# A change to a kernel

A Trainium2 kernel in raw Bass. Each change is traced through the code before it is run; then its result is given, and at the end why.

## The inputs

From the reference program:

~~~python
D_MODEL = 1024
BATCH = 1
SEQ = 512
DEPTH = 1
GRID_W = 64
CTX_LEN = 256
D_MIX = D_MODEL
RET_DIM = 64
RET_WIDTH = D_MIX // 2
RET_HEADS = RET_WIDTH // RET_DIM
RWKV_DIM = 64
RWKV_WIDTH = D_MIX - RET_WIDTH
RWKV_HEADS = RWKV_WIDTH // RWKV_DIM
DECAY_LORA = 64
ICLR_LORA = 64
GATE_LORA = 128
CHUNK = 128
CONV_W = 3
N_EXPERTS = 16
EC_CAPACITY = 2
D_EXPERT = D_MODEL
ROPE_BASE = 10000.0
NORM_EPS = 1e-6
RWKV_GN_EPS = 64e-5
RET_COLS = 5 * RET_WIDTH
RWKV_SPLITS = (RWKV_WIDTH, RWKV_WIDTH, RWKV_WIDTH, DECAY_LORA, DECAY_LORA, ICLR_LORA, GATE_LORA, GATE_LORA)
RWKV_COLS = sum(RWKV_SPLITS)
D_IN = RET_COLS + RWKV_COLS
DEPTH_2 = 2
N_MIXERS = 3
HEAD_DIM = 64
EPS = 1e-6
NEG_INF = -1e30
A_HEADS = D_MODEL // HEAD_DIM
A_WINDOWS = (128, 512, 2048)
A_DILATIONS = (1, 4, 16)
A_GROUPS = len(A_WINDOWS)
ROPE_THETA = 500000.0
ROPE_DIMS = HEAD_DIM // 4
B_CONV_WIDTH = 3
C_Q_HEADS = D_MODEL // HEAD_DIM
C_KV_HEADS = 4
C_THETA = 10000.0
Q_BLOCK = 128
D_FF = 4 * D_MODEL
def setup_inputs(seed=0):
    out = dict(first_inputs(seed))
    for name, value in second_inputs(seed + 1).items():
        if name != "x":
            out[name + "_2"] = value
    return out
def setup_inputs(seed=0):
    import zlib
    import numpy as np
    out = dict(_drawn_inputs(seed))
    spreads = {}
    factors = {'rwkv_lnx_b': 8.0,
     'norm1_2': 2.787,
     'a_q_gain_2': 8.0,
     'a_k_gain_2': 8.0,
     'norm2_2': 3.792}
    for name, (base, spread) in spreads.items():
        noise = np.random.default_rng([zlib.crc32(name.encode()), seed]).standard_normal(out[name].shape)
        drawn = base * np.exp(spread * noise) if base else spread * noise
        out[name] = __import__('jax').numpy.asarray(drawn.astype(out[name].dtype))
    for name, factor in factors.items():
        out[name] = (out[name] * factor).astype(out[name].dtype)
    return out
~~~

## The kernel

This version passes the check below. Parts that the changes do not touch are left out, as marked.

~~~python
from contextlib import ExitStack
import numpy as np
import concourse.bass as bass
from concourse import mybir
F32 = mybir.dt.float32
F32R = mybir.dt.float32r
U32 = mybir.dt.uint32
ALU = mybir.AluOpType
ACT = mybir.ActivationFunctionType
AX = mybir.AxisListType.X
P = 128
D = 1024
KD = D // P
T = 512
TC = 256
TA = T + TC
NT = T // P
NTC = TC // P
HD = 64
# ... lines 20 to 39 left out
class Buffers:
    pass
class Tally:
    def __init__(self, sem):
        self.sem, self.n = sem, 0
# ... lines 45 to 48 left out
    def mark(self, ins):
        self.n += 1
        ins.then_inc(self.sem, 1)
    def settle(self, eng):
        eng.wait_ge(self.sem, self.n)
# ... lines 54 to 58 left out
        self.slot, self.before = [], []
# ... lines 60 to 99 left out
    def load_until(self, sp, n):
        while self.loaded < len(self.panels) and self.before[self.loaded] < n and self.slot[self.loaded] < self.usable:
            p, s = self.loaded, self.slot[self.loaded]
            if self.before[p] >= 0:
                sp.wait_ge(self.used, self.before[p] + 1)
            for src, c in self.panels[p]:
                if c is None:
                    sp.dma_start(self.slots[s], src).then_inc(self.full[s], 16)
                    continue
                w = src.shape[1]
                sp.dma_start(self.view(self.slots[s], p)[:, :, c:c + w],
                             src.rearrange("(k p) n -> p k n", p=P)).then_inc(self.full[s], 16)
            self.loaded += 1
    def round_until(self, act, n):
        while self.rounded < len(self.split) and self.split[self.rounded] < n:
            q = self.rounded
            p = self.split[q]
            act.wait_ge(self.full[self.slot[p]], self.landed[p])
            if q >= 2:
                act.wait_ge(self.used, self.split[q - 2] + 1)
            self.nc.scalar.copy(self.view(self.hi[:, q % 2], p, True),
                                self.view(self.slots[self.slot[p]], p, True)).then_inc(self.hi_ready, 1)
            self.rounded += 1
    def reduce_until(self, pool, n):
        while self.reduced < len(self.split) and self.split[self.reduced] < n:
            q = self.reduced
            p = self.split[q]
            s = self.slot[p]
            pool.wait_ge(self.hi_ready, q + 1)
            self.nc.gpsimd.tensor_tensor(self.view(self.lo[:, s], p, True), self.view(self.slots[s], p, True),
                                         self.view(self.hi[:, q % 2], p, True).bitcast(F32), ALU.subtract).then_inc(self.lo_ready, 1)
            self.reduced += 1
# ... lines 132 to 148 left out
def dense_behind(nc, dst, left, right, ready, stop=KD):
# ... lines 150 to 160 left out
def consts():
# ... lines 162 to 167 left out
    low = [np.zeros((P, 2, CH), f) for _ in range(9)]
# ... lines 169 to 191 left out
    near = np.zeros((P, RET_H, 2, P))
# ... lines 193 to 242 left out
def front(nc, g, a, h_all, h_hi, h_lo):
    sem, st = g.sem, g.stream
    p0, n_panel = st.taken, 2 * D // PW
# ... lines 246 to 257 left out
    rooted = sem("pre_mix_root_ready")
# ... lines 259 to 264 left out
    step = Tally(sem("front_steps"))
# ... lines 266 to 269 left out
        for name, k, _ in group:
# ... lines 271 to 274 left out
    with ExitStack() as tmp, nc.Block() as block:
# ... lines 276 to 282 left out
        ms, rt, rs = (sb("pre_mix_" + n, [P, n_tile]) for n in ("ms", "rt", "rs"))
# ... lines 284 to 292 left out
        def _(sp):
            st.load_until(sp, p0 + n_panel)
        @block.gpsimd
        def _(pool):
            nc.gpsimd.memset(raw[:], EPS).then_inc(padded, 1)
            nc.gpsimd.memset(g.ones[:], 1.0)
            pool.wait_ge(scale_ready, 1)
            st.reduce_until(pool, p0 + n_panel + 1)
            for k in range(0, KD, 2):
                pool.wait_ge(rounded, k + 1)
                nc.gpsimd.tensor_tensor(h_lo[:, k, lat], h_all[:, k, lat], h_hi[:, k, lat].bitcast(F32), ALU.subtract)
            for k in range(KD):
                pool.wait_ge(rounded, KD + k + 1)
                nc.gpsimd.tensor_tensor(h_lo[:, k, ctx], h_all[:, k, ctx], h_hi[:, k, ctx].bitcast(F32), ALU.subtract)
        @block.scalar
        def _(act):
# ... lines 309 to 335 left out
            for k in range(KD + 1):
                if k < KD:
                    act.wait_ge(turned, KD + k + 1)
                    nc.scalar.activation(h_all[:, k, ctx], acc[(KD + k) % 3][:, 0:TC], ACT.Identity, scale=g.mix_scale[:, k, 1:2],
                                         bias=g.mod[:, k, 1:2]).then_inc(ctx_written, 1)
# ... lines 341 to 418 left out
class TokenNorm:
    def __init__(self, nc, g, tmp, name, x, banks, gain, permuted, out=None, shift=None, hi=None, lo=None, xn=None, junk=None):
        sb = lambda n, s: tmp.enter_context(nc.sbuf_tensor(name + n, s, F32))
        self.nc, self.g, self.x, self.banks, self.gain, self.shift = nc, g, x, banks, gain, shift
# ... lines 423 to 425 left out
        self.squared = g.sem(name + "_squares")
        self.rooted = g.sem(name + "_root_ready")
# ... lines 428 to 431 left out
        self.step = Tally(g.sem(name + "_steps"))
        self.junk = sb("_sq", [P, 2, D]) if junk is None else junk
        self.xn = sb("_xn", [P, NT, 2, D // 2]) if xn is None else xn
        self.ms, self.rt, self.rs = (sb(n, [P, NT]) for n in ("_ms", "_rt", "_rs"))
# ... lines 436 to 443 left out
    def scale(self, dve, j):
# ... lines 445 to 472 left out
    def lower(self, dve, k):
# ... lines 474 to 477 left out
        else:
            dve.wait_ge(self.rounded, k + 1)
            ins = self.nc.vector.scalar_tensor_tensor(self.lo[:, k], src, self.gain(k), self.hi[:, k].bitcast(F32), ALU.mult, ALU.subtract)
        ins.then_inc(self.written, 1)
class PostNorm:
    def __init__(self, nc, g, tmp, name, col, y, row, banks):
        sb = lambda n, s: tmp.enter_context(nc.sbuf_tensor(name + n, s, F32))
        self.nc, self.g, self.col, self.y, self.row, self.banks = nc, g, col, y, row, banks
# ... lines 486 to 488 left out
        self.squared = g.sem(name + "_squares")
        self.taken = g.sem(name + "_taken")
        self.meaned = g.sem(name + "_mean_ready")
        self.rooted = g.sem(name + "_root_ready")
        self.step = Tally(g.sem(name + "_steps"))
        self.diag = sb("_diag", [P, KD, P])
        self.junk = sb("_sq", [P, 2, 512])
        self.ms = sb("_ms", [P, NT, 2])
        self.rt, self.rs = (sb(n, [P, NT]) for n in ("_rt", "_rs"))
# ... lines 498 to 539 left out
def retention_inputs(nc, g, hT, q_tok, k_tok, v_tok, gates, rope, loads):
    sem, st = g.sem, g.stream
    p0 = st.taken
# ... lines 543 to 547 left out
    step = Tally(sem("ret_rope_steps"))
    with ExitStack() as tmp, nc.Block() as block:
# ... lines 550 to 555 left out
        def _(sp):
            for dst, src in loads:
                sp.dma_start(dst, src).then_inc(tables_loaded, 16)
            st.load_until(sp, p0 + n_panel)
# ... lines 560 to 595 left out
        def _(dve):
            for x, (dst, nt) in enumerate(parts):
                for i in range(nt):
                    if i + 1 < nt:
                        dve.wait_ge(filled, base[x] - x + i + 1)
                    else:
                        dve.wait_ge(st.used, p0 + 2 * x + 2)
                    nc.vector.tensor_copy(dst[:, i, :], acc[(base[x] + i) % 8][:]).then_inc(emptied, 1)
                if x == 0:
                    dve.wait_ge(tables_loaded, 16 * len(loads))
                if x < 2:
                    dve.wait_ge(emptied, base[x + 1])
                    rotate(dve, q_tok if x == 0 else k_tok[:, NTC:, :])
        @block.gpsimd
        def _(pool):
            st.reduce_until(pool, p0 + n_panel)
        @block.scalar
        def _(act):
            st.round_until(act, p0 + 8)
            for n in range(6, n_panel):
                act.wait_ge(st.used, p0 + n + 1)
                st.round_until(act, min(p0 + n + 3, p0 + n_panel))
                for h in range(2):
                    last = nc.scalar.activation(gates[:, 2 * (n - 6) + h, :], acc[2 * (n % 4) + h][:], ACT.Silu)
                last.then_inc(gated, 1)
def retention_states(nc, g, q_tok, k_tok, v_tok, qT, kT, S, fade, hop):
    sem = g.sem
# ... lines 623 to 625 left out
    summed = sem("ret_chunk_sums")
    step = Tally(sem("ret_state_steps"))
    n_chunk = NTC + NT
    jobs = [(x, hp) for hp in range(4) for x in "qk"]
    with ExitStack() as tmp, nc.Block() as block:
        vd = [tmp.enter_context(nc.sbuf_tensor(f"ret_vd{i}", [P, RET_H, 2, HD], F32)) for i in range(3)]
        acc = [tmp.enter_context(nc.psum_tensor(f"ret_t{i}", [P, 4, P], F32)) for i in range(2)]
        sums = [tmp.enter_context(nc.psum_tensor(f"ret_h{c}", [P, 4, 2, HD], F32)) for c in range(n_chunk)]
        @block.tensor
        def _(pe):
# ... lines 636 to 643 left out
            for c in range(n_chunk):
# ... lines 645 to 653 left out
                last.then_inc(summed, 1)
        @block.scalar
        def _(act):
            for n, (x, hp) in enumerate(jobs):
                act.wait_ge(turned, n + 1)
                src = acc[n % 2][:].rearrange("p t c -> p (t c)")
                if x == "q":
                    ins = nc.scalar.activation(qT[:, hp, :], src, ACT.Copy, scale=HD ** -0.5)
                else:
                    ins = nc.scalar.copy(kT[:, hp, :], src)
                ins.then_inc(written, 1)
        @block.vector
        def _(dve):
            V = nc.vector
            far = hop[:].unsqueeze(2).to_broadcast([P, 4, HD])
            def scale(c):
                if c >= 3:
                    dve.wait_ge(summed, c - 2)
# ... lines 672 to 675 left out
            def begin(d, t, first, then):
                dve.wait_ge(summed, max(first, then) + 1)
                step.link(dve, V.tensor_tensor(S[:, d, :, t], sums[first][:, :, d], far, ALU.mult))
                step.link(dve, V.tensor_tensor(S[:, d, :, t], S[:, d, :, t], sums[then][:, :, d], ALU.add))
            def move(d, t, before, c):
                dve.wait_ge(summed, c + 1)
                step.link(dve, V.tensor_tensor(S[:, d, :, t], S[:, d, :, before], far, ALU.mult))
                step.link(dve, V.tensor_tensor(S[:, d, :, t], S[:, d, :, t], sums[c][:, :, d], ALU.add))
            for c in range(4):
                scale(c)
            begin(0, 0, 0, 1)
            scale(4)
            begin(1, NT - 1, 1, 0)
            scale(5)
            for t in range(1, NT):
# ... lines 691 to 697 stand in the diff
    reached = sem("ret_queries_scaled")
    applied = sem("ret_applied")
    squared = sem("ret_squared")
    summed = sem("ret_sums_ready")
# ... lines 702 to 823 stand in the diff
    w = [x[0:n] for x in conv_taps(g, idx)]
    for src, t0, ln in parts:
        step.mark(nc.vector.tensor_scalar(out[0:n, t0:t0 + ln], src[0:n], w[1], None, ALU.mult))
    step.settle(dve)
    for src, t0, ln in parts:
        d = out[0:n, t0 + 1:t0 + ln]
        step.mark(nc.vector.scalar_tensor_tensor(d, src[0:n, 0:ln - 1], w[0], d, ALU.mult, ALU.add))
    step.settle(dve)
    for src, t0, ln in parts:
# ... lines 833 to 839 stand in the diff
    step = Tally(sem("rw_conv_steps"))
    tables_loaded = sem("rw_tables_loaded")
    low_active = sem("rw_decay_input_active")
    keyed = sem("rw_keys_values_projected")
    low_taps, pair_taps = 18, 15
    banks = [(5, 0, 1, 2), (3, 4, 5, 0), (1, 2, 3, 4), (5, 0, 1, 2)]
    convolved = [(0, 6, 12, 12), (15, 18, 30, 30), (30, 33, 45, 45), (45, 48, 60, 60)]
    with ExitStack() as tmp, nc.Block() as block:
        acc = [tmp.enter_context(nc.psum_tensor(f"rw_in{i}", [P, T], F32)) for i in range(6)]
        prep_banks = [tmp.enter_context(nc.psum_tensor(f"rw0_p{i}", [P, T], F32)) for i in range(2)]
# ... lines 850 to 855 stand in the diff
            sp.wait_ge(tables_loaded, 16 * len(loads))
        @block.tensor
# ... lines 858 to 870 stand in the diff
                free = convolved[hp]
                w = st.take_split(pe)
                if hp:
                    pe.wait_ge(step.sem, free[0])
                project(v[:], w, slice(0, P), lat)
                if hp == 1:
                    prep.decay(pe, 1)
# ... lines 878 to 888 left out
                project(kv[:, 0:TC], w, slice(P, 2 * P), ctx).then_inc(keyed, 1)
                pe.wait_ge(step.sem, free[3])
                project(r[:], w, slice(0, P), lat).then_inc(st.used, 1)
# ... lines 892 to 900 stand in the diff
            dve.wait_ge(st.used, p0 + 2)
            for d in range(2):
                conv(nc, dve, step, g, 14 + d, low.gl[:, d], [(acc[3 + d][:], 0, T)])
            def pair(hp):
                v, kv, k, r = (acc[i] for i in banks[hp])
                dve.wait_ge(keyed, hp + 1)
                conv(nc, dve, step, g, 4 + hp, rkv[hp].k, [(k[:], TC, T), (kv[:, 0:TC], 0, TC)])
# ... lines 908 to 911 left out
            dve.wait_ge(tables_loaded, 16 * len(loads))
# ... lines 913 to 921 left out
                prep.scale_rows(dve, d)
                prep.carries(dve, d)
            pair(2)
# ... lines 925 to 930 stand in the diff
            st.reduce_until(pool, p0 + 9)
            prep.scale_keys(pool, 1)
            prep.scale_normed(pool, 1)
# ... lines 934 to 939 stand in the diff
            act.wait_ge(step.sem, low_taps)
            nc.scalar.activation(low.gl[:], low.gl[:], ACT.Sigmoid)
            st.round_until(act, p0 + 6)
            prep.sigmoid(act, 0)
            prep.sigmoid(act, 1)
            st.round_until(act, p0 + 7)
# ... lines 946 to 952 left out
class RwkvPrep:
    def __init__(self, nc, g, hp, f, low, par, restart, temps, banks):
        nm = f"rw{hp}_"
        self.nc, self.g, self.hp, self.f, self.low, self.par, self.restart = nc, g, hp, f, low, par, restart
        self.banks = banks
# ... lines 958 to 963 left out
        self.logged = g.sem(nm + "norm_logged")
# ... lines 965 to 971 left out
        self.step = Tally(g.sem(nm + "prep_steps"))
# ... lines 973 to 976 left out
        self.sq = temp(6)
# ... lines 978 to 980 left out
    def decay(self, pe, d):
        e = slice(64 * d, 64 * (d + 1))
        x, y = self.banks[d]
        if d and self.shared:
            pe.wait_ge(self.sig_done, d)
        w = self.par.w2[e, self.hc]
        self.nc.tensor.matmul(x[:], w, self.low.wl[e, self.lat], start=True, stop=True)
        self.nc.tensor.matmul(y[:, 0:TC], w, self.low.wl[e, self.ctx], start=True, stop=True).then_inc(self.low_done, 1)
    def gate(self, pe):
# ... lines 990 to 994 left out
        self.nc.tensor.matmul(y[:, 0:TC], w, self.low.al[0:64, self.ctx], start=True, stop=True).then_inc(self.low_done, 1)
    def head_sums(self, pe):
# ... lines 997 to 1001 left out
        self.nc.tensor.matmul(y[:, 0:TC], self.g.headsum[:], self.sq[:, self.ctx], start=True, stop=True).then_inc(self.sums_done, 1)
    def bonus_sums(self, pe):
# ... lines 1004 to 1006 left out
        self.nc.tensor.matmul(self.banks[0][0][:], self.g.headsum[:], self.f.terms, start=True, stop=True).then_inc(self.sums_done, 1)
    def sigmoid(self, act, i):
        x, y = self.banks[i]
        dst = (self.sg + (self.ic,))[i]
        bias = self.col("w0", 4 * i + self.hp) if i < 2 else self.col("a0")
        act.wait_ge(self.low_done, i + 1)
        self.nc.scalar.activation(dst[:, self.lat], x[:], ACT.Sigmoid, bias=bias)
        self.nc.scalar.activation(dst[:, self.ctx], y[:, 0:TC], ACT.Sigmoid, bias=bias).then_inc(self.sig_done, 1)
    def root(self, act):
        act.wait_ge(self.bounded, 1)
        self.nc.scalar.activation(self.sq, self.sq, ACT.Ln).then_inc(self.logged, 1)
        act.wait_ge(self.logged, 1)
        self.nc.scalar.activation(self.sq, self.sq, ACT.Exp, scale=-0.5).then_inc(self.root_done, 1)
    def exps(self, act, d):
# ... lines 1021 to 1026 left out
        self.nc.scalar.activation(f.pn[:, d, :].unsqueeze(2), b3[:, :, mid:mid + 1], ACT.Exp, scale=DECAY).then_inc(self.exps_out, 1)
# ... lines 1028 to 1030 left out
        self.nc.scalar.activation(e1, e0, ACT.Exp, scale=DECAY).then_inc(self.exps_out, 1)
        self.nc.scalar.activation(e2, e2, ACT.Exp, scale=-DECAY).then_inc(self.exps_out, 1)
        act.wait_ge(self.exps_out, 4 * d + 2)
        self.nc.scalar.activation(e0, e0, ACT.Exp, scale=-DECAY).then_inc(self.exps_out, 1)
# ... lines 1035 to 1042 left out
    def squares(self, dve):
        V = self.nc.vector
        self.step.link(dve, V.tensor_scalar(self.kk, self.f.k, self.col("k_k"), None, ALU.mult))
        V.tensor_tensor(self.sq, self.kk, self.kk, ALU.mult).then_inc(self.sq_ready, 1)
    def bound(self, dve):
        V = self.nc.vector
# ... lines 1049 to 1051 left out
        V.tensor_scalar(self.sq[:, self.ctx], y[:, 0:TC], 1e-24, None, ALU.max).then_inc(self.bounded, 1)
    def accumulate(self, dve, d):
        V, sg, (e0, e1, e2) = self.nc.vector, self.sg[d], self.ex[d]
# ... lines 1055 to 1065 left out
        V, f = self.nc.vector, self.f
# ... lines 1067 to 1070 left out
    def norm_keys(self, dve):
        V = self.nc.vector
        dve.wait_ge(self.root_done, 1)
        V.tensor_tensor(self.kk, self.kk, self.sq, ALU.mult).then_inc(self.keys_normed, 1)
# ... lines 1075 to 1080 left out
        V, f, (e0, e1, e2) = self.nc.vector, self.f, self.ex[d]
# ... lines 1082 to 1086 left out
    def carries(self, dve, d):
        V, f = self.nc.vector, self.f
        NB = TA // CH
# ... lines 1090 to 1095 left out
class RwkvOut:
    def __init__(self, nc, g, hp, f, low, par, latT, banks):
        nm = f"rwo{hp}_"
        self.nc, self.g, self.hp, self.f, self.low, self.par, self.latT, self.banks = nc, g, hp, f, low, par, latT, banks
        self.shared = banks[1] is banks[0]
        self.g2_loaded = g.sem(nm + "g2_loaded")
        self.summed = g.sem(nm + "sums")
        self.centred = g.sem(nm + "centred")
        self.squared = g.sem(nm + "squared")
        self.square_summed = g.sem(nm + "square_sums")
        self.vared = g.sem(nm + "var_ready")
        self.logged = g.sem(nm + "logged")
        self.rooted = g.sem(nm + "rooted")
        self.gated = g.sem(nm + "gates")
        self.step = Tally(g.sem(nm + "steps"))
        self.y, self.sq = f.Y, f.R
# ... lines 1112 to 1114 left out
    def sums(self, pe, bonus_kept=None):
        if bonus_kept:
            pe.wait_ge(bonus_kept, 1)
        for d in range(2):
            self.nc.tensor.matmul(self.banks[0][d][:], self.g.headsum[:], self.y[:, d], start=True, stop=True).then_inc(self.summed, 1)
# ... lines 1120 to 1123 left out
    def gates(self, pe):
# ... lines 1125 to 1147 left out
    def finish(self, dve, i):
        V, step, d = self.nc.vector, self.step, i // 3
# ... lines 1150 to 1157 left out
        if i % 3 == 0:
            dve.wait_ge(self.rooted, d + 1)
            ins = V.scalar_tensor_tensor(y, y, self.col("lnx_w"), self.sq[:, d], ALU.mult, ALU.mult)
        elif i % 3 == 1:
            ins = V.scalar_tensor_tensor(y, y, self.col("lnx_b"), self.f.bonus, ALU.add, ALU.add)
        else:
            dve.wait_ge(self.gated, d + 1)
            ins = V.tensor_tensor(y, y, self.banks[2][d][:], ALU.mult)
# ... lines 1166 to 1169 left out
        self.nc, self.g, self.hp, self.rows = nc, g, hp, rows
        self.n_panel = D // PW
        self.p0 = g.stream.taken
        self.kept = g.sem(nm + "rows_kept")
        self.turned = g.sem(nm + "turned")
        self.step = Tally(g.sem(nm + "steps"))
# ... lines 1176 to 1200 left out
        V, g, hp, step = self.nc.vector, self.g, self.hp, self.step
# ... lines 1202 to 1210 left out
        elif hp in (0, 3):
            step.mark(V.tensor_tensor(g.post[:, hp // 3], g.mod[:, c0:c0 + KD, 0], gains(1 + 2 * (hp // 3)), ALU.mult))
def rwkv_scan(nc, g, hp, f, tri, prep_of, out_of, spare, mixed):
    sem = g.sem
# ... lines 1215 to 1225 left out
    step = Tally(sem(nm + "steps"))
    order = [list(range(NB)), list(range(NBC - 1, -1, -1)) + list(range(NB - 1, NBC - 1, -1))]
    states = [f"S{n}" for n in range(1, NB - 1)]
# ... lines 1229 to 1232 left out
    with ExitStack() as tmp, nc.Block() as block:
# ... lines 1234 to 1243 left out
        both = [carve(2 * NB).rearrange("p (s h) t -> p s h t", h=2) for _ in range(2)]
# ... lines 1245 to 1249 left out
        At, GT, H, Rp, S = M, both, AK, WV, E1
# ... lines 1251 to 1255 left out
        st, p0 = g.stream, g.stream.taken
# ... lines 1257 to 1261 left out
        head = lambda h: slice(HD * h, HD * (h + 1))
# ... lines 1263 to 1477 left out
        def _(sp):
            if out:
                out.load(sp)
            st.load_until(sp, p0 + mods.n_panel)
# ... lines 1482 to 1630 left out
    st = g.stream
    p0 = st.taken
# ... lines 1633 to 1636 left out
        def _(sp):
            out.load(sp)
            st.load_until(sp, p0 + 1)
        @block.gpsimd
        def _(pool):
            st.reduce_until(pool, p0 + 2)
        @block.tensor
        def _(pe):
            def tile(j):
                return dense_half(nc, begun[j][:], lambda a, k: part(a, k)[:, j * P:(j + 1) * P], lambda b, k: w[b][:, k, :], 0)
            out.sums(pe)
            w = st.take_split(pe)
            tile(0)
            out.square_sums(pe)
            tile(1)
            out.gates(pe)
            tile(2)
            tile(3).then_inc(st.used, 1)
        @block.scalar
        def _(act):
            out.squares(act)
            st.round_until(act, p0 + 2)
            out.root(act)
        @block.vector
        def _(dve):
            out.centre(dve)
            out.variance(dve)
            for i in range(7):
                out.finish(dve, i)
def project_rows(nc, g, name, part, x, norm_of, banks, begun=False, x_after=None, xn=None, junk=None):
    st = g.stream
    first = 1 if begun else 0
    p0 = st.taken - first
# ... lines 1670 to 1674 left out
        norm = norm_of(tmp, [b[:] for b in banks], xn=xn, junk=junk)
        @block.sync
        def _(sp):
            st.load_until(sp, p0 + n_panel)
        @block.tensor
        def _(pe):
            for n in range(first, n_panel):
                w = st.take_split(pe)
                for j in range(NT):
                    last = dense_half(nc, acc[NT * (n // 2) + j][:], lambda a, k: part(a, k)[:, j * P:(j + 1) * P],
                                      lambda b, k: w[b][:, k, :], n % 2)
                    if n % 2 and j + 1 < NT:
                        last.then_inc(filled, 1)
                last.then_inc(st.used, 1)
            pe.wait_ge(added, 1)
            norm.turn(pe)
        @block.scalar
        def _(act):
            st.round_until(act, p0 + n_panel + 1)
            for j in range(NT):
                norm.square(act, j)
                if j:
                    norm.root(act, j - 1)
            norm.root(act, NT - 1)
            for k in range(LEAD):
                norm.round(act, k)
        @block.gpsimd
        def _(pool):
            st.reduce_until(pool, p0 + n_panel + 1)
# ... lines 1704 to 1726 left out
    st = g.stream
    p0 = st.taken - 1
# ... lines 1729 to 1736 left out
        norm = norm_of(tmp, [b[:] for b in acc[0:4]])
# ... lines 1738 to 1740 left out
        def _(sp):
            for dst, src in x_loads:
                sp.dma_start(dst, src).then_inc(x_loaded, 16)
            for dst, src in loads:
                sp.dma_start(dst, src).then_inc(tables_loaded, 16)
            st.load_until(sp, p0 + n_panel)
            sp.wait_ge(tables_loaded, 16 * len(loads))
# ... lines 1748 to 1784 left out
        def _(pool):
            st.reduce_until(pool, p0 + n_panel)
# ... lines 1787 to 1808 left out
    sem = g.sem
# ... lines 1810 to 1825 left out
    step = Tally(sem("router_steps"))
# ... lines 1827 to 1838 left out
        logit, turn, both = bank[0], bank[1], bank[2:4]
        half = lambda b: b[:, 0:NT * E_N].rearrange("p (j e) -> p j e", j=NT)
        @block.sync
        def _(sp):
            g.stream.usable = SLOTS + 2
            g.stream.load_until(sp, g.stream.taken)
# ... lines 1845 to 1890 left out
        def _(act):
            def round_tokens(i):
                act.wait_ge(tok_turned, i + 1)
                nc.scalar.copy(by_row(h2[0], i), from_turn(i)).then_inc(tok_rounded, 1)
            for i in range(4):
                round_tokens(i)
            act.wait_ge(maxed, 1)
            nc.scalar.activation(aff[:], aff[:], ACT.Exp).then_inc(exps_ready, 1)
            for i in range(4, 2 * NT):
                round_tokens(i)
            for k in range(KD):
                act.wait_ge(gathered, k + 1)
                nc.scalar.copy(xsT[:, k, 0:512], bank[4 + k % 4][:]).then_inc(stored, 1)
# ... lines 1904 to 1970 left out
    sem, st = g.sem, g.stream
    p0 = st.taken
# ... lines 1973 to 1995 left out
        def _(sp):
            st.usable = g.spare_slots - 2
            st.load_until(sp, p0 + int(ends[-1]))
            sp.wait_ge(stepped, KD)
            st.usable = g.spare_slots
            st.load_until(sp, p0 + int(ends[-1]))
# ... lines 2002 to 2129 left out
    st = g.stream
    summed = g.sem("moe_summed")
    with ExitStack() as tmp, nc.Block() as block:
        acc = banks[4:8]
        norm = norm_of(tmp, [b[:] for b in banks])
# ... lines 2135 to 2152 left out
        def _(act):
            st.round_until(act, st.taken + 2)
            for j in range(NT):
                for h in range(2):
                    act.wait_ge(summed, 2 * j + h + 1)
                    post.square(act, j, h, acc[(2 * j + h) % 4][:])
                post.root(act, j)
                if j:
                    norm.root(act, j - 1)
                norm.square(act, j)
            norm.root(act, NT - 1)
            for k in range(LEAD):
                norm.round(act, k)
        @block.gpsimd
        def _(pool):
            st.reduce_until(pool, st.taken + 2)
# ... lines 2169 to 2199 left out
def dilated(nc, g, f, groups, acc, spill, tables, restore, moves, num, md, o_tok, o_hi, o_lo, others, ahead):
    sem, st = g.sem, g.stream
    p0 = st.taken
# ... lines 2203 to 2205 left out
    rooted = sem("a_root_ready")
    normed = sem("a_normed")
# ... lines 2208 to 2211 left out
    scored = sem("a_scored")
# ... lines 2213 to 2217 left out
    applied = sem("a_applied")
# ... lines 2219 to 2224 left out
    step = Tally(sem("a_steps"))
# ... lines 2226 to 2234 left out
        n, hp, i, s = units[u]
        return range(2 * i, 2 * i + 2) if is_near(n) else range(NT)
    with ExitStack() as tmp, nc.Block() as block:
        sc, tp = others[0:2], others[2]
# ... lines 2239 to 2244 left out
        low, den = md[:, :, :, 0], md[:, :, :, 1]
# ... lines 2246 to 2493 left out
        def _(pool):
            st.reduce_until(pool, p0 + 38)
        @block.vector
        def _(dve):
# ... lines 2498 to 2548 left out
            def rotate(i, h=slice(0, GH)):
                n = i // 2
                sq = groups[n].sq
# ... lines 2552 to 2701 left out
def mlp(nc, g, nm, yT, x, banks, ahead, norm_of=None, store=None):
    sem, st = g.sem, g.stream
    p0 = st.taken
# ... lines 2705 to 2707 left out
    squared = sem(nm + "_squared")
# ... lines 2709 to 2718 left out
        norm = norm_of(tmp, [b[:] for b in banks]) if norm_of else None
        added = sem(nm + "_tiles_added")
        @block.sync
        def _(sp):
            st.load_until(sp, p0 + len(order))
            if store:
                for j in range(NT):
                    sp.wait_ge(added, j + 1)
                    sp.dma_start(store[1][:, j], x[:, j]).then_inc(store[0], 16)
                sp.wait_ge(store[0], 16 * NT)
# ... lines 2729 to 2758 left out
        def _(pool):
            st.reduce_until(pool, p0 + len(order) + (1 if norm else 0))
# ... lines 2761 to 2826 left out
    sem, st = g.sem, g.stream
    p0 = st.taken
# ... lines 2829 to 2831 left out
    step = Tally(sem("gc_steps"))
# ... lines 2833 to 2843 left out
        norm = norm_of(tmp, [b[:] for b in banks])
        @block.sync
        def _(sp):
            st.load_until(sp, p1 + n_panel)
# ... lines 2848 to 2882 left out
        def _(pool):
            st.reduce_until(pool, p1 + n_panel + 1)
# ... lines 2885 to 2964 left out
def program(nc, a, out):
    with ExitStack() as ctx:
        g = Buffers()
        g.sb = lambda n, s, dt=F32: ctx.enter_context(nc.sbuf_tensor(n, s, dt))
        g.sb_in = lambda stack, n, s, dt=F32: stack.enter_context(nc.sbuf_tensor(n, s, dt))
        g.passing = []
        def sem(name):
            g.passing.append(nc.alloc_semaphore(name=name))
            return g.passing[-1]
        def retire():
            nc.clear_and_free_semaphores(g.passing)
            nc.all_engine_barrier()
            g.passing = []
# ... lines 2978 to 2981 left out
        g.sem = sem
        lasting = lambda n: ctx.enter_context(nc.semaphore(n))
        g.ident = g.sb("ident", [P, P])
        g.headsum = g.sb("headsum", [P, P])
        g.ones = g.sb("ones", [P, P])
        g.cols = g.sb("cols", [P, 3 * P])
        g.eps = g.cols[:, P - 1:P]
# ... lines 2989 to 3001 left out
        g.stream = st = Stream(nc, [g.ring[:, s] for s in range(SLOTS)], ring_lo, g.weight_hi, [lasting(f"slot{s}_full") for s in range(SLOTS)],
                               lasting("panels_used"), lasting("panels_hi_ready"), lasting("panels_lo_ready"))
# ... lines 3004 to 3010 left out
        for hp in range(4):
# ... lines 3012 to 3053 left out
        with ExitStack() as first:
            latT = g.sb_in(first, "latT", [P, KD, T])
            lat_lo = g.twin("latT_lo", [P, KD, T], F32R)
            with ExitStack() as mix:
                h_all = mix.enter_context(nc.sbuf_tensor("hT", [P, KD, TA], F32, side="right"))
                h_lo = g.twin("hT_lo", [P, KD, TA], F32R, "right")
                h_hi = mix.enter_context(nc.sbuf_tensor("hT_hi", [P, KD, TA], F32R, side="right"))
                hT = (h_hi[:], h_lo[:])
                front(nc, g, a, h_all, h_hi, h_lo)
                with ExitStack() as ret:
                    gates = g.sb_in(ret, "ret_gates", [P, KD, T])
                    v_tok = g.sb_in(ret, "ret_v", [P, NTC + NT, RET_W])
                    qT = g.sb_in(ret, "ret_qT", [P, 4, T])
                    kT = g.sb_in(ret, "ret_kT", [P, 4, T])
                    states = g.sb_in(ret, "ret_states", [P, 2, 4, NT, HD])
                    hop = g.sb_in(ret, "ret_hop", [P, 4])
                    fade = g.sb_in(ret, "ret_fade", [P, 2, RET_H])
                    near = latT[:, 4:8].rearrange("p k t -> p (k t)").rearrange("p (h d t) -> p h d t", h=RET_H, d=2)
                    reach = latT[:, 2:4].rearrange("p k t -> p (k t)").rearrange("p (h d t) -> p h d t", h=4, d=2)
                    with ExitStack() as tmp:
                        q_tok = g.sb_in(tmp, "ret_q", [P, NT, RET_W])
                        k_tok = g.sb_in(tmp, "ret_k", [P, NTC + NT, RET_W])
                        with ExitStack() as turns:
                            rope = g.sb_in(turns, "ret_rope_tab", [P, 2, NT, 32])
                            retention_inputs(nc, g, hT, q_tok, k_tok, v_tok, gates, rope,
# ... lines 3079 to 3086 stand in the diff
                rkv = [Buffers() for _ in range(4)]
                def pair(hp):
                    rkv[hp].rk, rkv[hp].v = buf(rw, f"rk{hp}", [T + TA]), buf(rw, f"v{hp}", [TA])
                    rkv[hp].r, rkv[hp].k = rkv[hp].rk[:, 0:T], rkv[hp].rk[:, T:T + TA]
                low.gl, Y = buf(rw, "gl", [2, T]), buf(rw, "Y", [2, T])
# ... lines 3092 to 3099 left out
                tri, restart = buf(rw, "tri", [9, 2, CH]), buf(rw, "restart", [TA])
                A, Bh, Kh = (buf(rw, n, [2, TA]) for n in ("A", "Bh", "Kh"))
                small = [[buf(rw, f"{n}{i}", [2, TA // CH]) for n in ("pc", "pm", "pn", "pe", "carry")] for i in range(2)]
                fs = [Buffers() for _ in range(4)]
                for hp, f in enumerate(fs):
# ... lines 3105 to 3110 left out
                    else:
                        old = rkv[hp - 1]
                        f.R, f.bonus = old.rk[:, 0:2 * T].rearrange("p (d t) -> p d t", d=2), old.v[:, 0:T]
                        f.less, f.terms = old.rk[:, 0:TA], old.rk[:, TA:TA + T]
                in_rows = lambda x, n: [x[:, i * TA:(i + 1) * TA] for i in range(n)]
                two_slots = g.ring[:, 3:SLOTS].rearrange("p s n -> p (s n)")
                unmixed = latT[:, 4:8].rearrange("p k t -> p (k t)")
# ... lines 3118 to 3124 stand in the diff
                prep_of = lambda banks: RwkvPrep(nc, g, hp + 1, fs[hp + 1], low, par, restart, temps, banks)
                out_of = lambda banks: RwkvOut(nc, g, hp - 1, fs[hp - 1], low, par, latT, banks)
                st.usable = 2 if hp < 3 else SLOTS
                rwkv_scan(nc, g, hp, fs[hp], tri, prep_of if hp < 3 else None, out_of if hp else None,
                          g.weight_spare[:] if hp < 3 else last_spare[:], (latT, ret_hi, lat_lo) if hp == 3 else None)
# ... lines 3130 to 3144 left out
            with ExitStack() as moe:
# ... lines 3146 to 3172 left out
                def normed(name, gain, layer, permuted):
# ... lines 3174 to 3183 left out
            with ExitStack() as att:
# ... lines 3185 to 3205 left out
                near = g.sb_in(att, "a_near", [P, NT, 2 * P])
# ... lines 3207 to 3263 left out
~~~

## The check

Each version is built for the chip and then run in the instruction-level simulator with its race detector on. The run must end, and the outputs must be finite and agree with the reference within bounds. A version can fail by a data race, a semaphore race, a deadlock, NaN or inf, wrong values, a read of memory that it has not written, or a refusal by the build. The simulator fills memory that was never written with NaN and refuses most reads of bytes that still belong to an earlier tile.

## Change 1, to the kernel above

~~~diff
--- before.py
+++ after.py
@@ -691,7 +691,7 @@
                 move(0, t, t - 1, NTC + t - 1)
             for t in range(NT - 2, -1, -1):
                 move(1, t, t + 1, NTC + t + 1)
-def retention(nc, g, qT, kT, v_tok, gates, S, near, reach, latT):
+def retention(nc, g, tmp, qT, kT, v_tok, gates, S, near, reach, latT):
     sem = g.sem
     scored = sem("ret_scored")
     decayed = sem("ret_decayed")
@@ -702,122 +702,128 @@
     logged = sem("ret_logs_ready")
     rooted = sem("ret_root_ready")
     normed = sem("ret_normed")
+    mixed = sem("ret_mixed")
     step = Tally(sem("ret_norm_steps"))
     head = lambda e: slice(HD * e, HD * (e + 1))
     tile = lambda t: slice(P * t, P * (t + 1))
-    with ExitStack() as tmp, nc.Block() as block:
-        dec = [tmp.enter_context(nc.sbuf_tensor(f"ret_dec{e}", [P, NT, 2, P], F32)) for e in range(2)]
-        qd = tmp.enter_context(nc.sbuf_tensor("ret_qd", [P, 2, T], F32))
-        sq = tmp.enter_context(nc.sbuf_tensor("ret_sq", [P, 2, T], F32))
-        rt = [tmp.enter_context(nc.sbuf_tensor(f"ret_rt{i}", [P, 2, T], F32)) for i in range(2)]
-        sc = [tmp.enter_context(nc.psum_tensor(f"ret_s{e}", [P, NT, P], F32)) for e in range(2)]
-        y = [tmp.enter_context(nc.psum_tensor(f"ret_y{i}", [P, 2, 2, 2, P], F32)) for i in range(2)]
-        ms = tmp.enter_context(nc.psum_tensor("ret_ms", [P, 2, T], F32))
-        by_half = lambda x: x.rearrange("p (b i t) -> p b i t", b=2, i=2)
-        @block.gpsimd
-        def _(pool):
-            g.stream.reduce_until(pool, g.stream.taken + 1)
-            pool.wait_ge(reached, 1)
-            g.stream.reduce_until(pool, g.stream.taken + 2)
-        @block.scalar
-        def _(act):
-            g.stream.round_until(act, g.stream.taken + 2)
-            for hp in range(4):
-                act.wait_ge(applied, hp + 1)
-                if hp:
-                    act.wait_ge(summed, hp)
+    dec = [tmp.enter_context(nc.sbuf_tensor(f"ret_dec{e}", [P, NT, 2, P], F32)) for e in range(2)]
+    qd = tmp.enter_context(nc.sbuf_tensor("ret_qd", [P, 2, T], F32))
+    sq = tmp.enter_context(nc.sbuf_tensor("ret_sq", [P, 2, T], F32))
+    rt = [tmp.enter_context(nc.sbuf_tensor(f"ret_rt{i}", [P, 2, T], F32)) for i in range(2)]
+    sc = [tmp.enter_context(nc.psum_tensor(f"ret_s{e}", [P, NT, P], F32)) for e in range(2)]
+    pair_sums = lambda i: tmp.enter_context(nc.psum_tensor(f"ret_y{i}", [P, 2, 2, 2, P], F32))
+    y = [pair_sums(0)]
+    ms = tmp.enter_context(nc.psum_tensor("ret_ms", [P, 2, T], F32))
+    y.append(pair_sums(1))
+    by_half = lambda x: x.rearrange("p (b i t) -> p b i t", b=2, i=2)
+    def gpsimd(pool):
+        g.stream.reduce_until(pool, g.stream.taken + 1)
+        pool.wait_ge(reached, 1)
+        g.stream.reduce_until(pool, g.stream.taken + 2)
+    def scalar(act):
+        g.stream.round_until(act, g.stream.taken + 2)
+        for hp in range(4):
+            act.wait_ge(applied, hp + 1)
+            if hp:
+                act.wait_ge(summed, hp)
+            for b in range(2):
+                last = nc.scalar.activation(sq[:, b], y[hp % 2][:, b].rearrange("p i d t -> p (i d t)"), ACT.Square)
+            last.then_inc(squared, 1)
+            act.wait_ge(summed, hp + 1)
+            if hp >= 2:
+                act.wait_ge(normed, hp - 1)
+            nc.scalar.activation(rt[hp % 2][:], ms[:], ACT.Ln, bias=g.eps, scale=1.0 / HD).then_inc(logged, 1)
+            act.wait_ge(logged, hp + 1)
+            nc.scalar.activation(rt[hp % 2][:], rt[hp % 2][:], ACT.Exp, scale=-0.5).then_inc(rooted, 1)
+    def tensor(pe):
+        def score(hp):
+            if hp:
+                pe.wait_ge(decayed, hp)
+            for t in range(NT):
+                for e in range(2):
+                    last = nc.tensor.matmul(sc[e][:, t], kT[head(e), hp, tile(t)], qT[head(e), hp, tile(t)], start=True, stop=True)
+            last.then_inc(scored, 1)
+        def apply(hp):
+            if hp >= 2:
+                pe.wait_ge(normed, hp - 1)
+            pe.wait_ge(decayed, hp + 1)
+            pe.wait_ge(reached, hp + 1)
+            for i in range(2):
                 for b in range(2):
-                    last = nc.scalar.activation(sq[:, b], y[hp % 2][:, b].rearrange("p i d t -> p (i d t)"), ACT.Square)
-                last.then_inc(squared, 1)
-                act.wait_ge(summed, hp + 1)
-                if hp >= 2:
-                    act.wait_ge(normed, hp - 1)
-                nc.scalar.activation(rt[hp % 2][:], ms[:], ACT.Ln, bias=g.eps, scale=1.0 / HD).then_inc(logged, 1)
-                act.wait_ge(logged, hp + 1)
-                nc.scalar.activation(rt[hp % 2][:], rt[hp % 2][:], ACT.Exp, scale=-0.5).then_inc(rooted, 1)
-        @block.tensor
-        def _(pe):
-            def score(hp):
-                if hp:
-                    pe.wait_ge(decayed, hp)
-                for t in range(NT):
+                    t = 2 * b + i
                     for e in range(2):
-                        last = nc.tensor.matmul(sc[e][:, t], kT[head(e), hp, tile(t)], qT[head(e), hp, tile(t)], start=True, stop=True)
-                last.then_inc(scored, 1)
-            def apply(hp):
-                if hp >= 2:
-                    pe.wait_ge(normed, hp - 1)
-                pe.wait_ge(decayed, hp + 1)
-                pe.wait_ge(reached, hp + 1)
-                for i in range(2):
-                    for b in range(2):
-                        t = 2 * b + i
-                        for e in range(2):
-                            h = 2 * hp + e
-                            nc.tensor.matmul(y[hp % 2][head(e), b, i].rearrange("p d t -> p (d t)"), v_tok[:, NTC + t, h * HD:(h + 1) * HD],
-                                             dec[e][:, t].rearrange("p d t -> p (d t)"), start=True, stop=False)
-                    for swap in range(2):
-                        for d in range(2):
-                            for b in ((0, 1), (1, 0))[swap]:
-                                e, t = (b + swap) % 2, 2 * b + i
-                                last = nc.tensor.matmul(y[hp % 2][head(e), b, i, d], S[head(e), d, hp, t], qd[head(e), d, tile(t)],
-                                                        start=False, stop=(d == 1))
-                last.then_inc(applied, 1)
-            def sums(hp):
-                pe.wait_ge(squared, hp + 1)
-                if hp:
-                    pe.wait_ge(logged, hp)
-                for b in range(2):
-                    last = nc.tensor.matmul(ms[:, b], g.headsum[:], sq[:, b, :], start=True, stop=True)
-                last.then_inc(summed, 1)
-            score(0)
-            for hp in range(4):
-                if hp + 1 < 4:
-                    score(hp + 1)
-                if hp:
-                    sums(hp - 1)
-                apply(hp)
-            sums(3)
-        @block.vector
-        def _(dve):
-            V = nc.vector
-            def decay(hp):
-                dve.wait_ge(scored, hp + 1)
-                if hp:
-                    dve.wait_ge(applied, hp)
-                for e in range(2):
+                        h = 2 * hp + e
+                        nc.tensor.matmul(y[hp % 2][head(e), b, i].rearrange("p d t -> p (d t)"), v_tok[:, NTC + t, h * HD:(h + 1) * HD],
+                                         dec[e][:, t].rearrange("p d t -> p (d t)"), start=True, stop=False)
+                for swap in range(2):
                     for d in range(2):
-                        last = V.tensor_tensor(dec[e][:, :, d], sc[e][:], near[:, 2 * hp + e, d].unsqueeze(1).to_broadcast([P, NT, P]), ALU.mult)
-                last.then_inc(decayed, 1)
+                        for b in ((0, 1), (1, 0))[swap]:
+                            e, t = (b + swap) % 2, 2 * b + i
+                            last = nc.tensor.matmul(y[hp % 2][head(e), b, i, d], S[head(e), d, hp, t], qd[head(e), d, tile(t)],
+                                                    start=False, stop=(d == 1))
+            last.then_inc(applied, 1)
+        def sums(hp):
+            pe.wait_ge(squared, hp + 1)
+            if hp:
+                pe.wait_ge(logged, hp)
+            for b in range(2):
+                last = nc.tensor.matmul(ms[:, b], g.headsum[:], sq[:, b, :], start=True, stop=True)
+            last.then_inc(summed, 1)
+        score(0)
+        for hp in range(4):
+            if hp + 1 < 4:
+                score(hp + 1)
+            if hp:
+                sums(hp - 1)
+            apply(hp)
+        sums(3)
+    def vector(dve):
+        V = nc.vector
+        def decay(hp):
+            dve.wait_ge(scored, hp + 1)
+            if hp:
+                dve.wait_ge(applied, hp)
+            for e in range(2):
                 for d in range(2):
-                    last = V.tensor_tensor(qd[:, d].rearrange("p (t i) -> p t i", t=NT), qT[:, hp, :].rearrange("p (t i) -> p t i", t=NT),
-                                           reach[:, hp, d].unsqueeze(1).to_broadcast([P, NT, P]), ALU.mult)
-                last.then_inc(reached, 1)
-            def norm(hp):
-                dve.wait_ge(rooted, hp + 1)
-                if hp:
-                    step.settle(dve)
-                both = [gates[:, 4 * d + hp, :] for d in range(2)]
-                scale = rt[hp % 2][:].rearrange("p b (i d t) -> p b i d t", i=2, d=2)
-                for d in range(2):
-                    step.mark(V.tensor_tensor(by_half(both[d]), by_half(both[d]), scale[:, :, :, d], ALU.mult))
+                    last = V.tensor_tensor(dec[e][:, :, d], sc[e][:], near[:, 2 * hp + e, d].unsqueeze(1).to_broadcast([P, NT, P]), ALU.mult)
+            last.then_inc(decayed, 1)
+            for d in range(2):
+                last = V.tensor_tensor(qd[:, d].rearrange("p (t i) -> p t i", t=NT), qT[:, hp, :].rearrange("p (t i) -> p t i", t=NT),
+                                       reach[:, hp, d].unsqueeze(1).to_broadcast([P, NT, P]), ALU.mult)
+            last.then_inc(reached, 1)
+        def norm(hp):
+            dve.wait_ge(rooted, hp + 1)
+            if hp:
                 step.settle(dve)
-                for d in range(2):
-                    last = V.tensor_tensor(by_half(both[d]), by_half(both[d]), y[hp % 2][:, :, :, d], ALU.mult)
-                    if d == 0:
-                        step.mark(last)
-                last.then_inc(normed, 1)
-                step.settle(dve)
-                dve.wait_ge(normed, hp + 1)
-                dst = latT[:, hp, :].rearrange("c (j p) -> c p j", j=NT)
-                f, b = (x.rearrange("c (p j) -> c p j", j=NT) for x in both)
-                step.mark(V.tensor_tensor(dst, f, b, ALU.add))
-            decay(0)
-            decay(1)
-            for hp in range(4):
-                if hp + 2 < 4:
-                    decay(hp + 2)
-                norm(hp)
+            both = [gates[:, 4 * d + hp, :] for d in range(2)]
+            scale = rt[hp % 2][:].rearrange("p b (i d t) -> p b i d t", i=2, d=2)
+            for d in range(2):
+                step.mark(V.tensor_tensor(by_half(both[d]), by_half(both[d]), scale[:, :, :, d], ALU.mult))
+            step.settle(dve)
+            for d in range(2):
+                last = V.tensor_tensor(by_half(both[d]), by_half(both[d]), y[hp % 2][:, :, :, d], ALU.mult)
+                if d == 0:
+                    step.mark(last)
+            last.then_inc(normed, 1)
+            step.settle(dve)
+            dve.wait_ge(normed, hp + 1)
+            dst = latT[:, hp, :].rearrange("c (j p) -> c p j", j=NT)
+            f, b = (x.rearrange("c (p j) -> c p j", j=NT) for x in both)
+            last = V.tensor_tensor(dst, f, b, ALU.add)
+            if hp + 1 < 4:
+                step.mark(last)
+            else:
+                last.then_inc(mixed, 1)
+        decay(0)
+        decay(1)
+        for hp in range(4):
+            if hp + 2 < 4:
+                decay(hp + 2)
+            norm(hp)
+    r = Buffers()
+    r.gpsimd, r.scalar, r.tensor, r.vector = gpsimd, scalar, tensor, vector
+    r.normed, r.logged, r.mixed = normed, logged, mixed
+    return r
 def conv_taps(g, idx):
     return [g.cols[:, g.col[f"conv{t}"] + idx:g.col[f"conv{t}"] + idx + 1] for t in range(3)]
 def conv(nc, dve, step, g, idx, out, parts, n=P):
@@ -833,7 +839,7 @@
         d = out[0:n, t0:t0 + ln - 1]
         step.mark(nc.vector.scalar_tensor_tensor(d, src[0:n, 1:ln], w[2], d, ALU.mult, ALU.add))
     step.settle(dve)
-def rwkv_project(nc, g, hT, low, rkv, loads, prep_of):
+def rwkv_project(nc, g, hT, low, rkv, loads, prep_of, ret):
     sem, st = g.sem, g.stream
     p0 = st.taken
     lat, ctx = slice(TC, TA), slice(0, TC)
@@ -850,6 +856,8 @@
         prep = prep_of([prep_banks] * 4)
         @block.sync
         def _(sp):
+            st.load_until(sp, p0 + 3)
+            sp.wait_ge(ret.mixed, 1)
             for dst, src in loads:
                 sp.dma_start(dst, src).then_inc(tables_loaded, 16)
             st.load_until(sp, p0 + 10)
@@ -858,13 +866,16 @@
         def _(pe):
             def project(dst, w, c, tokens):
                 return dense(nc, dst, lambda a, k: w[a][:, k, c], lambda b, k: hT[b][:, k, tokens])
+            ret.tensor(pe)
             w = st.take_split(pe)
             project(acc[0][:], w, slice(0, P), lat)
             project(acc[1][:, 0:TC], w, slice(0, P), ctx)
+            pe.wait_ge(ret.normed, 3)
             project(acc[2][0:64, :], w, slice(P, P + 64), lat)
             project(acc[1][0:64, TC:T], w, slice(P, P + 64), ctx).then_inc(st.used, 1)
             w = st.take_split(pe)
             project(acc[3][:], w, slice(0, P), lat)
+            pe.wait_ge(ret.logged, 4)
             project(acc[4][:], w, slice(P, 2 * P), lat).then_inc(st.used, 1)
             for hp in range(4):
                 v, kv, k, r = (acc[i] for i in banks[hp])
@@ -892,9 +903,11 @@
                 if hp == 0:
                     pe.wait_ge(tables_loaded, 16 * len(loads))
                     pe.wait_ge(low_active, 1)
+                    pe.wait_ge(ret.normed, 4)
                     prep.decay(pe, 0)
         @block.vector
         def _(dve):
+            ret.vector(dve)
             dve.wait_ge(st.used, p0 + 1)
             conv(nc, dve, step, g, 12, low.wl, [(acc[0][:], TC, T), (acc[1][:, 0:TC], 0, TC)])
             conv(nc, dve, step, g, 13, low.al, [(acc[2][:], TC, T), (acc[1][:, TC:T], 0, TC)], 64)
@@ -925,6 +938,7 @@
             pair(3)
         @block.gpsimd
         def _(pool):
+            ret.gpsimd(pool)
             st.reduce_until(pool, p0 + 8)
             prep.scale_keys(pool, 0)
             prep.scale_normed(pool, 0)
@@ -934,6 +948,7 @@
             st.reduce_until(pool, p0 + 10)
         @block.scalar
         def _(act):
+            ret.scalar(act)
             st.round_until(act, p0 + 4)
             act.wait_ge(step.sem, 12)
             nc.scalar.activation(low.wl[:], low.wl[:], ACT.Tanh).then_inc(low_active, 1)
@@ -3079,8 +3094,7 @@
                                              [(rope[:], a["c_rope"]), (hop[:], a["c_ret_hop"]), (fade[:], a["c_ret_fade"]),
                                               (near, a["c_ret_near"]), (reach, a["c_ret_reach"])])
                         retention_states(nc, g, q_tok, k_tok, v_tok, qT, kT, states, fade, hop)
-                    retention(nc, g, qT, kT, v_tok, gates, states, near, reach, latT)
-                retire()
+                    retained = retention(nc, g, ret, qT, kT, v_tok, gates, states, near, reach, latT)
                 rw = first.enter_context(ExitStack())
                 buf = lambda stack, n, shape: g.sb_in(stack, "rw_" + n, [P] + shape)
                 low, par = Buffers(), Buffers()
@@ -3118,7 +3132,7 @@
                 temps = in_rows(two_slots, 5) + in_rows(unmixed, 2) + in_rows(Y[:].rearrange("p d t -> p (d t)"), 1)
                 rwkv_project(nc, g, hT, low, rkv, [(tri[:], a["c_tri"]), (par.w2[:], a["rwkv_w2"]), (par.a2[0:64, :], a["rwkv_a2"]),
                                                    (restart[:], a["c_restart"])],
-                             lambda banks: RwkvPrep(nc, g, 0, fs[0], low, par, restart, temps, banks))
+                             lambda banks: RwkvPrep(nc, g, 0, fs[0], low, par, restart, temps, banks), retained)
             par.g2_rows = a["rwkv_g2"].rearrange("d p n -> p d n")
             temps = in_rows(g.ring[:, 2:SLOTS].rearrange("p s n -> p (s n)"), 8)
             for hp in range(4):
~~~

### Trace

1. Inventory, in diff order.
   - `retention` takes a `tmp` stack and has no `Block` of its own. Its SBUF tensors and its PSUM tensors `sc`, `y`, `ms` enter that stack, in the order sc0, sc1, y0, ms, y1.
   - Its four engine bodies become functions held in `r`. A semaphore `mixed` replaces the last `step.mark`.
   - `rwkv_project` gains `ret`. Its SP queue loads to `p0 + 3`, then waits `ret.mixed`, then issues the table loads.
   - PE runs `ret.tensor(pe)` first and gains waits on `normed` 3, `logged` 4 and `normed` 4.
   - DVE, Pool and ACT each call their `ret` body first.
   - The caller passes `ret` as the stack, drops a `retire()`, and passes `retained` on.

2. PSUM: do the new bank users collide with the old ones? Each `sc` is 4*128 fp32 = 2 KiB, one bank. Each `y` is 1024 fp32, two banks, and `ms` is two. In the new order: sc0=0, sc1=1, y0=2-3, ms=4-5, y1=6-7. The `with ExitStack() as ret` body ends before `rw = first.enter_context(...)`, so the banks are released. `rw_in0..5` then take 0-5 and `rw0_p0..1` take 6-7, if allocation is sequential.
   - acc[0], acc[1] overlay `sc`. Its last reader is `decay(3)`, and `apply(3)` on PE waits `decayed` >= 4, so this closes.
   - acc[2], acc[3] overlay y0. Its last user is `norm(2)`, whose second multiply brings `normed` to 3. `pe.wait_ge(ret.normed, 3)` stands before acc[2].
   - acc[4], acc[5] overlay `ms`. The last read is the Ln of hp=3, `logged` 4, which is waited before acc[4].
   - The prep banks overlay y1, last read in `norm(3)`. `normed` 4 is waited before `prep.decay(pe, 0)`.
   The bank reuse is ordered as printed.

3. SBUF: can rw buffers be written while retention still reads its own? The table DMAs wait `mixed` 1, which the last add of `norm(3)` raises on completion. The first conv on DVE waits `st.used` >= p0+1. PE raises that after `ret.tensor`, so PE's reads of `dec`, `qd`, `sq`, `v_tok` and `S` are over. ACT's last write to `rt` raised `rooted` 4, and DVE waited for it. The final add and the first conv are on DVE itself: a read of `gates`, then a write of `low.wl`, whose place is set in left-out lines. No fault shows here.

4. Dropped `retire()`: do the semaphores still fit? The retention semaphores now live until a later `retire()`. The Trainium skill gives 256 per NeuronCore. The allocations of the scans and the position of the next retire are in left-out lines, so the total cannot be formed. The verdict does not rest on it.

5. SP order: does `st.load_until(sp, p0 + 3)` before the `mixed` wait starve anything? `load_until` waits only on `used` of earlier panels in a slot. Retention consumes no panel, and the first PE panels after `ret.tensor` are p0 and p0+1. If PE stays on those until `mixed`, nothing is missing. With correct stream bounds this order seems free of a cycle. It leaves the question of what bounds the other queues use.

6. Stream bounds inside the moved bodies. `gpsimd` has `g.stream.reduce_until(pool, g.stream.taken + 1)`, and `scalar` begins with `g.stream.round_until(act, g.stream.taken + 2)`. Both read `taken` when the body is executed, not when `retention` is called. Formerly these ran in a block whose `tensor` body takes no panel, so `taken` was the first unused panel. What is `taken` at the new call?

7. In `rwkv_project`, `p0 = st.taken` is read at entry, and all its own bounds use `p0`. The block bodies stand in the order sync, tensor, vector, gpsimd, scalar. The tensor body calls `w = st.take_split(pe)` twice before the pair loop and visibly at least once per `hp`, so at least 6 times. SP's own bound `p0 + 10` fits 10 in all. The body of `take_split` is left out, but `p0 = st.taken` at the head of each function, with consecutive panel counts, makes sense only if taking advances `taken`. If the bodies are traced as they are declared, `ret.gpsimd(pool)` and `ret.scalar(act)` run with `taken` at p0+6 or more, probably p0+10.

8. ACT by hand, with bound p0+12 (or at least p0+8). The loop is `while ... self.split[self.rounded] < n`. Panels p0 and p0+1 are rounded if not already done; their `used` waits concern earlier panels. For panel p0+2, taking consecutive split panels, `act.wait_ge(self.used, self.split[q - 2] + 1)` becomes `used >= p0+1`. All these instructions come before ACT's first retention activation.

9. Who raises `used` to p0+1? It is `project(acc[1][0:64, TC:T], ...).then_inc(st.used, 1)` on PE, after `ret.tensor(pe)`. Inside that, PE runs score(0), score(1), apply(0), score(2), then `sums(0)` with `pe.wait_ge(squared, 1)`. `squared` is raised only by ACT's `ACT.Square` instructions, which sit behind ACT's wait for `used >= p0+1`. PE therefore stops at `squared` 1 and ACT stops at `used` p0+1, each held by the other.

10. Can another engine break the cycle? DVE does decay(0), decay(1) and decay(2); `norm(0)` then waits `rooted` 1 from ACT. SP, after panel p0+2, waits `mixed`, which comes from DVE. Pool's bound, p0+11, places `reduce_until` before `pool.wait_ge(reached, 1)`; it waits `hi_ready` for panels that ACT never rounds. No queue raises `used`. Even the smallest visible count (6 takes) keeps p0+2 inside the bound, so the exact count does not matter. Tracing ACT's body before PE's would undo it, but the bodies are declared the other way round.

11. Weighing. Bank reuse, SBUF reuse and the DMA wait are guarded. The semaphore total is open and would show as a build refusal. The fault with a printed chain is the late reading of `g.stream.taken`: ACT rounds panels ahead that need PE's progress, while PE needs ACT's squares. That holds on every schedule. The forecast is a deadlock, found before any output is written.

Verdict before the run: it deadlocks (chance of passing: 10 in 100).

### Result

The version deadlocked.

~~~text
DeadlockException: Deadlock detected!
simulate(): machine quiescent with 32 timeline(s) still parked — deadlock:
  core 0 I-1476: parked on SemWait { wait: SyncWait { sync_type: semaphore, id: 110, ant_name: Some("panels_used"), wait_mode: sem_ge_imm, wait_value: Some(19), wait_reg: None }, receive_overhead_ns: 0 }
  core 0 I-1558: parked on SemWait { wait: SyncWait { sync_type: semaphore, id: 154, ant_name: Some("ret_squared"), wait_mode: sem_ge_imm, wait_value: Some(1), wait_reg: None }, receive_overhead_ns: 29 }
  core 0 I-2350: parked on SemWait { wait: SyncWait { sync_type: semaphore, id: 153, ant_name: Some("ret_applied"), wait_mode: sem_ge_imm, wait_value: Some(2), wait_reg: None }, receive_overhead_ns: 7 }
[cut]
~~~

## Trying a fix

Steps 6 to 9 found it. `panels_used` 19 is step 8's ACT wait for p0+1, with p0 likely 18; `ret_squared` 1 is PE's wait in `sums(0)`. The cut message names no engines. `retention` must read `taken` when called, for both ACT and Pool bounds.

~~~diff
--- before.py
+++ after.py
@@ -694,4 +694,5 @@
 def retention(nc, g, tmp, qT, kT, v_tok, gates, S, near, reach, latT):
     sem = g.sem
+    p0 = g.stream.taken
     scored = sem("ret_scored")
     decayed = sem("ret_decayed")
@@ -718,9 +719,9 @@
     by_half = lambda x: x.rearrange("p (b i t) -> p b i t", b=2, i=2)
     def gpsimd(pool):
-        g.stream.reduce_until(pool, g.stream.taken + 1)
+        g.stream.reduce_until(pool, p0 + 1)
         pool.wait_ge(reached, 1)
-        g.stream.reduce_until(pool, g.stream.taken + 2)
+        g.stream.reduce_until(pool, p0 + 2)
     def scalar(act):
-        g.stream.round_until(act, g.stream.taken + 2)
+        g.stream.round_until(act, p0 + 2)
         for hp in range(4):
             act.wait_ge(applied, hp + 1)
~~~

`retention` is called before `rwkv_project` takes a panel, so ACT rounds only p0 and p0+1 and needs no `used` from this block. ACT then reaches its squares, and PE passes `sums(0)`. No space or semaphore is added. The remaining risk is a hidden race on reused SBUF or PSUM, or an SP wait inside `load_until(sp, p0 + 3)`; the printed waits appear to cover both. Chance of passing: 80 in 100.

The patched version passed the check.

The pass confirms that reading `taken` at the call ends the deadlock; it does not show which bound was needed, since no hunk ran alone, and the patched version was not run on a chip. It cures the fault and gives up no overlap. "`panels_used` 19 is step 8's ACT wait" is most likely false: I-1476 comes before PE's I-1558, while the scalar body is declared after PE's, so it is most likely SP's wait in `load_until(sp, p0 + 3)`.

## Why change 1 failed

Two in-order queues must not each wait for an increment queued behind the other's wait; the rule comes from the code and the message. Before the change, `retention` had its own block, in which no panel is taken, so a late reading of `taken` did no harm. A chip would hang too (not run): the Trainium skill's hang guide names unsatisfiable semaphore waits as a cause.

The trace in hindsight. The trace's forecast of a deadlock was right. Steps 6 to 9 decided it.
Step 10 is false in "DVE does decay(0), decay(1) and decay(2); `norm(0)` then waits `rooted` 1". `decay(2)` begins with `dve.wait_ge(applied, hp)` at 2, while PE has raised `applied` once, so DVE parks there, as the message shows. Its "SP, after panel p0+2, waits `mixed`" is most likely false too: `n` in `load_until` bounds `self.before[self.loaded]`, not the panel loaded, so SP most likely stops earlier, at `used` p0+1. The cycle is unaffected.
Step 7 rested on the left-out `take_split` and on tracing order; the patched version, which only reads `taken` earlier, supports both. The semaphore total left open in step 4 and the bank layout of step 2 passed the check in the patched version.

To carry over. When a block body becomes a function called from another block, check each builder-side counter it reads, such as `taken`, for the value it holds when the body is finally traced. Then follow any lookahead bound it sets to the semaphore that the other queues must raise.
